# A change to a kernel

A Trainium2 kernel in Tile. Each change is traced through the code before it is run; then its result is given, and at the end why.

## The inputs

From the reference program:

~~~python
D_MODEL = 2048
BATCH = 1
SEQ = 256
DEPTH = 2
N_MIXERS = 2
N_HEADS = 16
HEAD_DIM = D_MODEL // N_HEADS
ROT_DIM = HEAD_DIM // 4
ROPE_THETA = 500000.0
EPS = 1e-6
A_KV_HEADS = 4
IDX_HEADS = 16
IDX_DIM = 64
IDX_ROT_DIM = IDX_DIM // 4
IDX_TOPK_MAX = 256
A_QBLOCK = 128
A_IN = N_HEADS * HEAD_DIM + 2 * A_KV_HEADS * HEAD_DIM + IDX_HEADS * IDX_DIM + IDX_DIM + IDX_HEADS
MOBA_BLOCK = 256
MOBA_TOPK = 3
B_QBLOCK = 32
B_IN = 3 * N_HEADS * HEAD_DIM
D_FF = -(-8 * D_MODEL // (3 * 256)) * 256
N_A = (DEPTH + 1) // 2
N_B = DEPTH // 2
kernel_name = "hybrid_dsa_moba_sandwich_adaln"
_drawn_inputs = setup_inputs
def setup_inputs(seed: int = 0) -> dict:
    key = jax.random.key(seed)
    ks = jax.random.split(key, 13)
    f32 = jnp.float32
    hd = N_HEADS * HEAD_DIM
    x = jax.random.normal(ks[0], (BATCH, SEQ, D_MODEL), f32)
    c = jax.random.normal(ks[1], (BATCH, D_MODEL), f32)
    start = jax.random.randint(ks[2], (BATCH, 1), 0, 4096, dtype=jnp.int32)
    positions = start + jnp.arange(SEQ, dtype=jnp.int32)[None, :]
    a_w_in = jax.random.normal(ks[3], (N_A, D_MODEL, A_IN), f32) * D_MODEL ** -0.5
    a_w_o = jax.random.normal(ks[4], (N_A, hd, D_MODEL), f32) * hd ** -0.5
    b_w_in = jax.random.normal(ks[5], (N_B, D_MODEL, B_IN), f32) * D_MODEL ** -0.5
    b_w_o = jax.random.normal(ks[6], (N_B, hd, D_MODEL), f32) * hd ** -0.5
    ada_w = jax.random.normal(ks[7], (DEPTH, D_MODEL, 6 * D_MODEL), f32) * (0.5 * D_MODEL ** -0.5)
    ada_b = jax.random.normal(ks[8], (DEPTH, 6 * D_MODEL), f32) * 0.01
    norm_g = 1.0 + 0.02 * jax.random.normal(ks[9], (DEPTH, 4, D_MODEL), f32)
    ffn_w_in = jax.random.normal(ks[10], (DEPTH, D_MODEL, 2 * D_FF), f32) * D_MODEL ** -0.5
    ffn_w_out = jax.random.normal(ks[11], (DEPTH, D_FF, D_MODEL), f32) * D_FF ** -0.5
    return {"x": x, "c": c, "positions": positions,
            "a_w_in": a_w_in, "a_w_o": a_w_o, "b_w_in": b_w_in, "b_w_o": b_w_o,
            "ada_w": ada_w, "ada_b": ada_b, "norm_g": norm_g,
            "ffn_w_in": ffn_w_in, "ffn_w_out": ffn_w_out}
def setup_inputs(seed=0):
    import zlib
    import numpy as np
    out = dict(_drawn_inputs(seed))
    spreads = {}
    factors = {}
    for name, (base, spread) in spreads.items():
        noise = np.random.default_rng([zlib.crc32(name.encode()), seed]).standard_normal(out[name].shape)
        drawn = base * np.exp(spread * noise) if base else spread * noise
        out[name] = __import__('jax').numpy.asarray(drawn.astype(out[name].dtype))
    for name, factor in factors.items():
        out[name] = (out[name] * factor).astype(out[name].dtype)
    return out
~~~

## The kernel

This version passes the check below.

~~~python
from contextlib import ExitStack
import numpy as np
import concourse.bass as bass
import concourse.tile as tile
from concourse import mybir
F32 = mybir.dt.float32
F32R = mybir.dt.float32r
I32 = mybir.dt.int32
AF = mybir.ActivationFunctionType
ALU = mybir.AluOpType
AX = mybir.AxisListType
D = 2048
S = 256
P = 128
KT = D // P
DEPTH = 2
N_HEADS = 16
HD = 128
ROT = 32
KV = 4
IH = 16
ID = 64
IROT = 16
TOPK = 64
DFF = 5632
FT = DFF // P
CUTS = (0, 8, 15, 22)
EPS = 1e-6
APART = 4
WARM = 10
THETA = 500000.0
QSCALE = float(HD ** -0.5)
ISCALE = float(IH ** -0.5 * ID ** -0.5)
NEG = -3.0e38
RS = 9.0 / 64.0
GONE = -3.4e38
TWO_PI_HI = 6.28125
TWO_PI_MID = float(np.float32(2 * np.pi - 6.28125).view(np.uint32).__and__(np.uint32(0xFFFFE000)).view(np.float32))
TWO_PI_LO = float(np.float32(2 * np.pi - 6.28125 - TWO_PI_MID))
INV_2PI = float(np.float32(1.0 / (2 * np.pi)))
ROUND_MAGIC = 12582912.0
PI_SAFE = 3.1415925
def trunk(ctx, tc, xT, xn, c, c_cols, pos, consts, mod_b, gains, ada, ada_rows, a_small, a_in, a_o, b_in, b_o, f_in, f_out, out):
    nc = tc.nc
    V, A, T, G = nc.vector, nc.scalar, nc.tensor, nc.gpsimd
    one = ctx.enter_context(tc.tile_pool(name="one", bufs=1))
    blk = ctx.enter_context(tc.tile_pool(name="blk", bufs=20))
    wp = ctx.enter_context(tc.tile_pool(name="wp", bufs=4))
    tmp = ctx.enter_context(tc.tile_pool(name="tmp", bufs=4))
    sm = ctx.enter_context(tc.tile_pool(name="sm", bufs=3))
    psum = ctx.enter_context(tc.tile_pool(name="psum", bufs=5, space=bass.MemoryType.PSUM))
    dram = ctx.enter_context(tc.tile_pool(name="dram", bufs=1, space=bass.MemoryType.DRAM))
    psum_a = ctx.enter_context(tc.tile_pool(name="psum_a", bufs=3, space=bass.MemoryType.PSUM))
    def big(dt=F32, shape=(P, 2, 512)):
        return blk.tile(list(shape), dt, tag="blk", name="blk")
    def t2(shape=(P, 2, 256), dt=F32):
        return tmp.tile(list(shape), dt, tag="t2", name="t2")
    def t1(w=S):
        return tmp.tile([P, w], F32, tag="t1", bufs=8, name="t1")
    def soft(shape):
        return tmp.tile(shape, F32, tag="soft", bufs=3, name="soft")
    def bank():
        return psum_a.tile([P, 512], F32, tag="bank", name="bank")
    def acc():
        return psum.tile([P, 512], F32, tag="acc", name="acc")
    c_b = one.tile([P, D], F32, name="c_b")
    c_row = wp.tile([P, D], F32, tag="ada", bufs=2, name="ada")
    nc.sync.dma_start(c_row[0:1, :], c)
    ones_m = one.tile([P, P], F32, name="ones_m")
    V.memset(ones_m, 1.0 / D)
    x_tile = one.tile([P, KT * S], F32, name="x")
    x = x_tile.rearrange("p (k s) -> p k s", k=KT)
    x_tok = x_tile.rearrange("p (t d) -> p t d", t=2)
    for j in range(0, KT, 4):
        nc.sync.dma_start(x[:, j:j + 4, :], xT[:, j:j + 4, :])
    for i in range(4):
        cb = acc()
        T.matmul(cb, ones_m[0:1, :], c_row[0:1, 512 * i:512 * i + 512], start=True, stop=True)
        A.activation(c_b[:, 512 * i:512 * i + 512], cb, AF.Silu, scale=float(D))
    modraw = one.tile([P, DEPTH * 6 * KT], F32, name="modraw")
    modlate = one.tile([P, 2 * KT], F32, name="modlate")
    def small_inputs():
        modb = one.tile([P, DEPTH * 6 * KT], F32, name="modb")
        nc.sync.dma_start(modb, mod_b)
        gain = one.tile([P, DEPTH * 4 * KT], F32, name="gain")
        nc.sync.dma_start(gain, gains)
        cst = one.tile([P, 4], F32, name="cst")
        nc.sync.dma_start(cst, consts)
        c_col = one.tile([P, KT], F32, name="c_col")
        nc.sync.dma_start(c_col, c_cols)
        A.activation(c_col, c_col, AF.Silu)
        return modb, gain, cst, c_col
    jp = t2((P, P))
    G.iota(jp, pattern=[[1, P]], base=0, channel_multiplier=-1, allow_small_or_imprecise_dtypes=True)
    ident = one.tile([P, P], F32, name="ident")
    V.tensor_scalar(ident, jp, 0.0, None, op0=ALU.is_equal)
    scaled_ident = one.tile([P, P], F32, name="scaled_ident")
    V.tensor_scalar(scaled_ident, ident, RS, None, op0=ALU.mult)
    tri1 = one.tile([P, S], F32, name="tri1")
    V.memset(tri1[:, :P], 0.0)
    tri = tri1[:, P:]
    V.tensor_scalar(tri, jp, 0.0, NEG, op0=ALU.is_gt, op1=ALU.mult)
    def rope_tables(col, cos_t, sin_t):
        posi = tmp.tile([P, S], I32, tag="t2", name="posi")
        nc.sync.dma_start(posi, pos.to_broadcast([P, S]))
        ang = t2((P, S))
        V.tensor_copy(ang, posi)
        V.tensor_scalar(ang, ang, cst[:, col:col + 1], None, op0=ALU.mult)
        n = t2((P, S))
        V.tensor_scalar(n, ang, INV_2PI, ROUND_MAGIC, op0=ALU.mult, op1=ALU.add)
        V.tensor_scalar(n, n, ROUND_MAGIC, None, op0=ALU.subtract)
        for part in (TWO_PI_HI, TWO_PI_MID, TWO_PI_LO):
            V.scalar_tensor_tensor(ang, n, -part, ang, op0=ALU.mult, op1=ALU.add)
        V.tensor_scalar(ang, ang, PI_SAFE, -PI_SAFE, op0=ALU.min, op1=ALU.max)
        A.activation(sin_t, ang, AF.Sin)
        A.activation(n, ang, AF.Sin, scale=0.5)
        V.tensor_mul(n, n, n)
        V.tensor_scalar(cos_t, n, -2.0, 1.0, op0=ALU.mult, op1=ALU.add)
        V.tensor_scalar(sin_t, sin_t, cst[:, col + 1:col + 2], None, op0=ALU.mult)
    def mod_col(layer, part, j):
        i = (layer * 6 + part) * KT + j
        return slice(i, i + 1)
    def ada_tile(layer, part, j):
        w = wp.tile([P, D], F32, tag="ada", bufs=2, name="ada")
        nc.sync.dma_start(w, ada[layer, part * KT + j])
        V.scalar_tensor_tensor(w, w, 1.0, c_b, op0=ALU.mult, op1=ALU.mult,
                               accum_out=modraw[:, mod_col(layer, part, j)])
    def ada_halves(part, j):
        for i, sums in enumerate((modraw, modlate)):
            w = big(F32, (P, D // 2))
            nc.sync.dma_start(w, ada[0, part * KT + j, :, i * (D // 2):(i + 1) * (D // 2)])
            V.scalar_tensor_tensor(w, w, 1.0, c_b[:, i * (D // 2):(i + 1) * (D // 2)], op0=ALU.mult, op1=ALU.mult,
                                   accum_out=sums[:, mod_col(0, part, j)])
    row_bank = []
    def ada_row_tile(layer, part, k):
        w = wp.tile([P, D], F32, tag="ada", bufs=2, name="ada")
        nc.sync.dma_start(w, ada_rows[k])
        if k == 0:
            row_bank.append(acc())
        b = row_bank[-1]
        for q in range(4):
            T.matmul(b[32 * q:32 * q + 32, :], c_col[:, k:k + 1].to_broadcast([P, 32]), w[:, 512 * q:512 * q + 512],
                     start=k == 0, stop=k == KT - 1, tile_position=(0, 32 * q))
        if k < KT - 1:
            return
        rows = t2((P, 512))
        A.activation(rows, b, AF.Copy)
        tb = bank()
        for i in range(4):
            T.transpose(tb[:, i * P:(i + 1) * P], rows[:, i * P:(i + 1) * P], ident)
        i = (layer * 6 + part) * KT
        V.tensor_copy(modraw[:, i:i + KT].rearrange("p (q i) -> p q i", q=4),
                      tb.rearrange("p (i q z) -> p q i z", i=4, q=4)[:, :, :, 0])
    class Pace:
        queue = []
        rate = 0.0
        due = 0.0
        ahead = False
    def ada_steps(n):
        for _ in range(min(n, len(Pace.queue))):
            fn, *args = Pace.queue.pop(0)
            fn(*args)
    def pace(parts, rate):
        assert not Pace.queue, len(Pace.queue)
        Pace.queue = [(ada_tile, layer_, p, j) for layer_, p in parts for j in range(KT)]
        Pace.rate, Pace.due = rate, 0.0
    def tick(dma):
        Pace.due += Pace.rate
        while Pace.due >= 1.0 and Pace.queue:
            Pace.due -= 1.0
            with tc.issue_after(dma.ins):
                ada_steps(1)
    def cols(t, layer, part, per):
        i = (layer * per + part) * KT
        return t[:, i:i + KT]
    def scale_cols(layer, part, norm):
        out = sm.tile([P, KT], F32, tag="cols", name="cols", bufs=8)
        V.tensor_add(out, cols(modraw, layer, part, 6), cols(modb, layer, part, 6))
        V.scalar_tensor_tensor(out, out, 1.0, cols(gain, layer, norm, 4), op0=ALU.add, op1=ALU.mult)
        return out
    def shift_cols(layer, part):
        out = sm.tile([P, KT], F32, tag="cols", name="cols", bufs=8)
        V.tensor_add(out, cols(modraw, layer, part, 6), cols(modb, layer, part, 6))
        return out
    def gate_cols(layer, part, norm):
        out = sm.tile([P, KT], F32, tag="cols", name="cols", bufs=8)
        V.tensor_add(out, cols(modraw, layer, part, 6), cols(modb, layer, part, 6))
        V.tensor_mul(out, out, cols(gain, layer, norm, 4))
        return out
    def row_of(col):
        b = bank()
        T.transpose(b[:KT, :P], col, ident)
        sb = sm.tile([KT, P], F32, tag="row", name="row", bufs=1)
        A.activation(sb, b[:KT, :P], AF.Copy, scale=RS)
        d = dram.tile([1, D], F32, tag="row", name="row_d", bufs=2)
        nc.sync.dma_start(d.rearrange("o (k p) -> (o k) p", p=P), sb)
        halves = [big(F32, (P, D // 2)) for _ in range(2)]
        for i, half in enumerate(halves):
            nc.sync.dma_start(half, d[:, i * (D // 2):(i + 1) * (D // 2)].to_broadcast([P, D // 2]))
        return [halves[g // 2][:, 512 * (g % 2):512 * (g % 2) + 512] for g in range(4)]
    def split(dst_hi, dst_lo, src):
        return A.activation(dst_hi, src, AF.Copy), V.tensor_sub(dst_lo, src, dst_hi)
    def load_split(src, kk, width, own=None, after=None):
        raw = wp.tile([P, kk, width], F32, tag="raw", bufs=5, name="raw")
        dma = nc.sync.dma_start(raw, src)
        if own == "blk":
            hi, lo = (big(F32R, (P, kk, width)) for _ in range(2))
        elif own == "ada":
            both = wp.tile([P, 2, kk, width], F32R, tag="ada", bufs=2, name="ada")
            hi, lo = both[:, 0], both[:, 1]
        else:
            hi = wp.tile([P, kk, width], F32R, tag="hi", bufs=4, name="hi")
            lo = wp.tile([P, kk, width], F32R, tag="lo", bufs=4, name="lo")
        if after:
            with tc.issue_after(after[0].ins):
                A.activation(hi, raw, AF.Copy)
            with tc.issue_after(after[1].ins):
                V.tensor_sub(lo, raw, hi)
        elif Pace.ahead:
            with tc.high_priority(offset=100):
                split(hi, lo, raw)
        else:
            split(hi, lo, raw)
        if not own and not after:
            tick(dma)
        return hi, lo
    class Group:
        def __init__(self, srcs, kk, widths, hs, half=False, new=acc, lone=False):
            self.srcs, self.kk, self.widths, self.hs, self.half = srcs, kk, widths, hs, half
            self.lone = lone
            if half and lone:
                self.acc = [new()[:, :S] for _ in widths]
            elif half:
                self.banks = [new() for _ in widths[::2]]
                self.acc = [self.banks[i // 2][:w, (i % 2) * S:(i % 2 + 1) * S] for i, w in enumerate(widths)]
            else:
                self.acc = [new() for _ in widths]
            self.nk = kk * len(srcs)
        def part(self, i, fs, hi, lo):
            def each():
                for f in fs:
                    o = sum(self.widths[:f])
                    for r in range(self.kk):
                        k = i * self.kk + r
                        yield f, self.acc[f], self.widths[f], k, self.hs(k), hi[:, r, o:o + self.widths[f]], lo[:, r, o:o + self.widths[f]]
            def wide(ends):
                for f, a, w, k, h, w_hi, _ in each():
                    if (k == self.nk - 1) == ends:
                        T.matmul(a[:w, :], w_hi, h, start=k == 0, stop=k == self.nk - 1)
            if self.half:
                for f, a, w, k, h, w_hi, w_lo in each():
                    first = k == 0 and (self.lone or f % 2 == 0)
                    T.matmul(a, w_hi, h[:, :S], start=first, stop=False, skip_group_check=True)
                    T.matmul(a, w_hi, h[:, S:], start=False, stop=False, skip_group_check=True)
                for f, a, w, k, h, w_hi, w_lo in each():
                    T.matmul(a, w_lo, h[:, :S], start=False, stop=k == self.nk - 1, skip_group_check=True)
                return
            wide(False)
            for f, a, w, k, h, _, w_lo in each():
                T.matmul(a[:w, S:], w_lo, h[:, :S], start=False, stop=False)
            wide(True)
        def load(self, i, own=None, after=None):
            return load_split(self.srcs[i], self.kk, sum(self.widths), own, after)
        def step(self, i, halves=None):
            hi, lo = halves or self.load(i)
            self.part(i, range(len(self.widths)), hi, lo)
        def run(self, apart=1):
            n = len(self.srcs) - apart
            for i in range(n):
                self.step(i)
            last = [load_split(self.srcs[i], self.kk, sum(self.widths)) for i in range(n, n + apart)]
            for f in range(len(self.widths)):
                for i, (hi, lo) in enumerate(last):
                    self.part(n + i, [f], hi, lo)
            return self
    def evac(dst, g, f, scale=1.0):
        a, w = g.acc[f], g.widths[f]
        if g.half:
            A.activation(dst, a, AF.Copy, scale=scale)
            return
        r = t1()
        A.activation(r[:w], a[:w, S:], AF.Copy, scale=scale)
        if scale == 1.0:
            V.tensor_add(dst, a[:w, :S], r[:w])
        else:
            V.scalar_tensor_tensor(dst, a[:w, :S], scale, r[:w], op0=ALU.mult, op1=ALU.add)
    class TokenGroup:
        def __init__(self, srcs, kk, hs, new=(acc, acc)):
            self.srcs, self.kk, self.hs = srcs, kk, hs
            self.accs = [f() for f in new]
            self.nk = kk * len(srcs)
        def load(self, i, own=None, after=None):
            return load_split(self.srcs[i], self.kk, 512, own, after)
        def part(self, i, ts, hi, lo):
            for t in ts:
                for r in range(self.kk):
                    k = i * self.kk + r
                    h = self.hs(k)
                    for c in (0, S):
                        T.matmul(self.accs[t], h[:, c + t * P:c + (t + 1) * P], hi[:, r, :],
                                 start=k == 0 and c == 0, stop=False)
            for t in ts:
                for r in range(self.kk):
                    k = i * self.kk + r
                    T.matmul(self.accs[t], self.hs(k)[:, t * P:(t + 1) * P], lo[:, r, :],
                             start=False, stop=k == self.nk - 1)
        def step(self, i, halves=None):
            hi, lo = halves or self.load(i)
            self.part(i, range(2), hi, lo)
        def run(self, apart=0, waiting=()):
            n = len(self.srcs) - apart
            for i in range(n):
                self.step(i)
                while i == 1 and waiting:
                    waiting.pop(0)()
            self.left = [(i, *self.load(i)) for i in range(n, len(self.srcs))]
            return self
        def close(self, t):
            for i, hi, lo in self.left:
                self.part(i, [t], hi, lo)
        def warm(self, other, n):
            i, hi, _ = self.left[-1]
            for r in range(n):
                T.matmul(other.accs[0], self.hs(i * self.kk)[:, :P], hi[:, 0, :], start=True, stop=True)
        def out(self):
            v = big()
            for t in range(2):
                A.activation(v[:, t, :], self.accs[t], AF.Copy)
            return v
    def rsqrt_cols(v, n=2):
        y = sm.tile([P, n], F32, tag="ny", name="ny", bufs=5)
        z = sm.tile([P, n], F32, tag="nu", name="nu")
        m = sm.tile([P, n], F32, tag="nm", name="nm")
        V.tensor_scalar(y.bitcast(I32), v.bitcast(I32), -0.5, 1597463007.0, op0=ALU.mult, op1=ALU.add)
        V.tensor_scalar(m, v, RS, None, op0=ALU.mult)
        for w in (v, m):
            for t in range(n):
                c = slice(t, t + 1)
                V.scalar_tensor_tensor(z[:, c], y[:, c], w[:, c], y[:, c], op0=ALU.mult, op1=ALU.mult)
            V.scalar_tensor_tensor(z, z, -10.0 / 3.0, z, op0=ALU.add, op1=ALU.mult)
            end = V.scalar_tensor_tensor(y, z, 5.0, y, op0=ALU.add, op1=ALU.mult)
        return y, end
    def by_token(y):
        rb = bank()
        for t in range(2):
            T.matmul(rb[:, t * P:(t + 1) * P], y[:, t:t + 1].to_broadcast([P, P]), scaled_ident, start=True, stop=True)
        r = tmp.tile([P, S], F32, tag="r", bufs=1, name="r")
        A.activation(r, rb[:, :S], AF.Copy)
        return r
    def pick(ps, i):
        return ps.rearrange("p (t c) -> p t c", t=4)[:, 2 * i:2 * i + 2, 0]
    def sum_rows(ps, i, sq, start=True, stop=True):
        for t in range(2):
            T.matmul(ps[:, (2 * i + t) * P:(2 * i + t + 1) * P], sq[:, t * P:(t + 1) * P], ones_m,
                     start=start and t == 0, stop=stop and t == 1, skip_group_check=True)
    def bc(r, n):
        return r[:, None, :].to_broadcast([P, n, S])
    def x_norm():
        ps = bank()
        for j in range(0, KT, 2):
            sq = t2()
            A.activation(sq, x[:, j:j + 2, :], AF.Square)
            V.tensor_add(sq[:, 0, :], sq[:, 0, :], sq[:, 1, :])
            sum_rows(ps, 0, sq[:, 0, :], j == 0, j == KT - 2)
        v = sm.tile([P, 2], F32, tag="x2", bufs=1, name="x2")
        V.tensor_scalar(v, pick(ps, 0), EPS, None, op0=ALU.add)
        return by_token(rsqrt_cols(v)[0]), v
    class Tail:
        def __init__(self, g_c, x2=None):
            self.row, self.x2, self.y = row_of(g_c), x2, None
            self.st = sm.tile([P, 6, 4], F32, tag="st", name="st", bufs=2)
            self.r1, self.r2 = [None] * 2, [None] * 2
        def take(self, g, grp, ts=(0, 1), kept=None):
            if self.y is None:
                self.y = kept or []
            if len(self.y) == g:
                self.y.append(big())
            for t in ts:
                self.one(g, t, grp.accs[t], kept)
            if g == 2:
                n = 2 if self.x2 is None else 6
                self.three = sm.tile([P, 6], F32, tag="three", name="three", bufs=2)
                V.tensor_reduce(self.three[:, :n], self.st[:, :n, 0:3], axis=AX.X, op=ALU.add)
                V.tensor_scalar(self.three[:, 0:2], self.three[:, 0:2], D * EPS, None, op0=ALU.add)
        def one(self, g, t, y, kept):
            out = self.y[g][:, t, :]
            if kept:
                s = t2((P, 512))
                V.tensor_add(s, y, out)
                y = s
            sums = [self.st[:, 2 * i + t, g:g + 1] for i in range(3)]
            A.activation(t2((P, 512)), y, AF.Square, accum_out=sums[0])
            V.tensor_mul(out, y, self.row[g])
            if self.x2 is not None:
                V.scalar_tensor_tensor(t2((P, 512)), out, 1.0, x_tok[:, t, 512 * g:512 * g + 512], op0=ALU.mult,
                                       op1=ALU.mult, accum_out=sums[1])
                A.activation(t2((P, 512)), out, AF.Square, accum_out=sums[2])
        def total(self, i, t, scale):
            v = sm.tile([P, 1], F32, tag="tot%d" % i, name="tot")
            n = 2 * i + t
            V.tensor_scalar(v, self.st[:, n, 3:4], self.three[:, n:n + 1], scale, op0=ALU.add, op1=ALU.mult)
            return v
        def norms(self, t):
            r1, end = rsqrt_cols(self.total(0, t, 1.0 / D), 1)
            self.r1[t] = r1
            if self.x2 is None:
                return end
            xy, gg = self.total(1, t, 2.0 / D), self.total(2, t, 1.0 / D)
            v = sm.tile([P, 1], F32, tag="nv", name="nv")
            V.scalar_tensor_tensor(v, gg, r1, xy, op0=ALU.mult, op1=ALU.add)
            V.scalar_tensor_tensor(v, v, r1, self.x2[:, t:t + 1], op0=ALU.mult, op1=ALU.add)
            V.tensor_scalar(v, v, EPS, None, op0=ALU.max)
            self.r2[t], end = rsqrt_cols(v, 1)
            return end
        def add_to_x(self, t, f, w):
            xs = x_tok[:, t, f:f + w]
            y = self.y[f // 512][:, t, f % 512:f % 512 + w]
            V.scalar_tensor_tensor(xs, y, self.r1[t], xs, op0=ALU.mult, op1=ALU.add)
            return xs
        def finish(self, grp, kept):
            n = 2
            grp.close(0)
            self.take(3, grp, [0], kept)
            end = self.norms(0)
            grp.close(1)
            sums = [acc() for _ in range(n)]
            for g in range(n):
                T.matmul(sums[g], ident, x_tok[:, 1, 512 * g:512 * g + 512], start=True, stop=False)
            with tc.issue_after(end.ins):
                self.take(3, grp, [1], kept)
                self.norms(1)
            for t in range(2):
                if t:
                    diag = t1()[:, :P]
                    V.tensor_scalar(diag, ident, self.r1[1], None, op0=ALU.mult)
                for g in range(4):
                    xs = x_tok[:, t, 512 * g:512 * g + 512]
                    if t and g < n:
                        T.matmul(sums[g], diag, self.y[g][:, t, :], start=False, stop=True)
                        A.activation(xs, sums[g], AF.Copy)
                    else:
                        self.add_to_x(t, 512 * g, 512)
                    nc.sync.dma_start(out[t * P:(t + 1) * P, 512 * g:512 * g + 512], xs)
    def cross(tail, last, kept, a_c, s_c, groups, squares):
        h = []
        gs = groups(lambda k: h[k // 2][:, k % 2, :])
        halves = [[g.load(jj, own=own) for g in gs] for jj, own in enumerate(("ada", "blk"))]
        a_r = sm.tile([P, KT], F32, tag="cols", name="cols", bufs=8)
        V.tensor_scalar(a_r, a_c, RS, None, op0=ALU.mult)
        scaled = {}
        def unit(jj, t):
            w = 256 if jj < 2 else 512
            if w == 256 or jj % 2 == 0:
                xs = tail.add_to_x(t, 256 * jj, w)
                scaled[t] = t1() if w == 256 else t2((P, 512))
                A.activation(scaled[t], xs, AF.Copy, scale=tail.r2[t])
            b = bank()
            for i in range(2):
                c = P * i + (256 * jj) % w
                T.transpose(b[:, i * P:(i + 1) * P], scaled[t][:, c:c + P], ident)
            if t == 0:
                h.append(big(F32R))
            f = t1().rearrange("p (i s) -> p i s", i=2)
            c, d = (slice(2 * jj + i, 2 * jj + i + 1) for i in range(2))
            V.tensor_scalar(f[:, 0, :], b[:, :P], a_r[:, c], s_c[:, c], op0=ALU.mult, op1=ALU.add)
            A.activation(f[:, 1, :], b[:, P:2 * P], AF.Identity, scale=a_r[:, d], bias=s_c[:, d])
            return split(h[jj][:, :, t * P:(t + 1) * P], h[jj][:, :, S + t * P:S + (t + 1) * P], f)
        def parts(jj, t):
            for g, hl in zip(gs, halves[jj]):
                g.part(jj, [t], *hl)
        last.close(0)
        tail.take(3, last, [0], kept)
        end = tail.norms(0)
        unit(0, 0)
        last.close(1)
        last.warm(gs[0], WARM)
        with tc.issue_after(end.ins):
            tail.take(3, last, [1], kept)
        unit(1, 0)
        parts(0, 0)
        parts(1, 0)
        end = tail.norms(1)
        after = unit(0, 1)
        with tc.issue_after(end.ins):
            unit(1, 1)
        parts(0, 1)
        parts(1, 1)
        for jj in range(2, KT // 2):
            halves.append([g.load(jj, after=after if jj == 2 else None) for g in gs])
            with tc.issue_after(end.ins):
                for t in range(2):
                    unit(jj, t)
            for t in range(2):
                parts(jj, t)
        x2 = None
        if squares:
            sx = sm.tile([P, 2, 4], F32, tag="sx", name="sx", bufs=1)
            for t in range(2):
                for g in range(4):
                    A.activation(t2((P, 512)), x_tok[:, t, 512 * g:512 * g + 512], AF.Square, accum_out=sx[:, t, g:g + 1])
            x2 = sm.tile([P, 2], F32, tag="x2", bufs=1, name="x2")
            V.tensor_reduce(x2, sx, axis=AX.X, op=ALU.add)
            V.tensor_scalar(x2, x2, 1.0 / D, EPS, op0=ALU.mult, op1=ALU.add)
        return h, gs, x2
    SWAP16 = [(i + 16) % 32 for i in range(32)]
    SWAP8 = [(i + 8) % 16 if i < 16 else i for i in range(32)]
    def rope_heads(t):
        q, s, u = t1(), t1(), t1()
        for j in range(4):
            A.activation(q[ROT * j:ROT * (j + 1), :], t[0:ROT, j, :], AF.Copy)
        V.stream_shuffle(out=s, in_=q, mask=SWAP16)
        V.tensor_mul(s, s, sin_q)
        V.tensor_mul(u, q, cos_q)
        V.tensor_add(u, u, s)
        for j in range(4):
            A.activation(t[0:ROT, j, :], u[ROT * j:ROT * (j + 1), :], AF.Copy)
    def rope_index(t, m):
        s = t2()[:, :m, :]
        V.stream_shuffle(out=s, in_=t, mask=SWAP8)
        V.tensor_mul(s, s, bc(sin_i, m))
        u = t2()[:, :m, :]
        V.tensor_mul(u, t, bc(cos_i, m))
        V.tensor_add(t, u, s)
    def attend(q, v, heads, o_tiles, mask0, mask1):
        o_tiles += [big(F32R) for _ in range(2)]
        first = bank()
        for n, (qi, kt, vc, h) in enumerate(heads):
            T.matmul(first[:, n * P:(n + 1) * P], q[:, qi, 0:P], kt[:, 0:P], start=True, stop=True)
        second = []
        for half in range(2):
            b = bank()
            for n in range(2):
                qi, kt, vc, h = heads[2 * half + n]
                T.matmul(b[:, n * S:(n + 1) * S], q[:, qi, P:2 * P], kt, start=True, stop=True)
            second.append(b)
        def softmax(ps, m, width, mask):
            p = soft([P, m, width])
            mx = sm.tile([P, m], F32, tag="mx", name="mx")
            rs = sm.tile([P, m], F32, tag="rs", name="rs")
            for i in range(m):
                V.tensor_tensor_reduce(p[:, i, :], ps[:, i * width:(i + 1) * width], mask, 1.0, NEG, ALU.add, ALU.max,
                                       mx[:, i:i + 1])
            V.tensor_scalar(mx, mx, -1.0, None, op0=ALU.mult)
            for i in range(m):
                A.activation(p[:, i, :], p[:, i, :], AF.Exp, bias=mx[:, i:i + 1], accum_out=rs[:, i:i + 1])
            V.reciprocal(rs, rs)
            for i in range(m):
                A.activation(p[:, i, :], p[:, i, :], AF.Copy, scale=rs[:, i:i + 1])
            return p
        p0 = softmax(first, 4, P, mask0)
        for half in range(2):
            p1 = softmax(second[half], 2, S, mask1)
            for n in range(2):
                qi, kt, vc, h = heads[2 * half + n]
                pt = bank()
                T.transpose(pt[:, 0:P], p0[:, 2 * half + n, :], ident)
                T.transpose(pt[:, P:2 * P], p1[:, n, 0:P], ident)
                T.transpose(pt[:, 2 * P:3 * P], p1[:, n, P:2 * P], ident)
                ps = tmp.tile([P, 3 * P], F32, tag="pT", bufs=2, name="pT")
                A.activation(ps, pt[:, :3 * P], AF.Copy)
                o = bank()
                T.matmul(o[:, 0:S], v[:, 0, vc], ps[:, 0:S], start=True, stop=False)
                T.matmul(o[:, P:S], v[:, 1, vc], ps[:, S:S + P], start=False, stop=True)
                dst = o_tiles[h // 2]
                split(dst[:, h % 2, :S], dst[:, h % 2, S:], o[:, :S])
    def ffn_groups(layer, which):
        return lambda hs: [TokenGroup([f_in[layer, n, i] for i in range(KT // 2)], 2, hs) for n in which]
    def activate(grp, act):
        uts = []
        for t in range(2):
            gt, ut = t1(), t1()
            A.activation(gt, grp.accs[t][:, 256:], AF.Silu)
            V.tensor_mul(ut, grp.accs[t][:, :256], gt)
            uts.append(ut)
        def turn():
            b = bank()
            for t in range(2):
                for i in range(2):
                    T.transpose(b[:, i * S + t * P:i * S + (t + 1) * P], uts[t][:, i * P:(i + 1) * P], ident)
            split(act[:, :, :S], act[:, :, S:], b.rearrange("p (i s) -> p i s", i=2))
        return turn
    def ffn(layer, h, first, tail):
        hs = lambda k: h[k // 2][:, k % 2, :]
        ready = list(first)
        parts = list(zip(CUTS, CUTS[1:]))
        kept = []
        for n, (start, end) in enumerate(parts):
            acts, waiting = [], []
            for i in range(start, end):
                grp = ready.pop(0) if ready else ffn_groups(layer, [i])(hs)[0].run(waiting=waiting)
                acts.append(big(F32R))
                waiting.append(activate(grp, acts[-1]))
            ends = n == len(parts) - 1
            if ends:
                tail = tail()
            for g in range(4):
                grp = TokenGroup([f_out[layer, g, i] for i in range(start, end)], 2,
                                 lambda k: acts[k // 2][:, k % 2, :]).run(APART if ends and g == 3 else 0, waiting)
                if ends and g < 3:
                    tail.take(g, grp, kept=kept)
                elif not ends:
                    if n == 0:
                        kept.append(big())
                    for t in range(2):
                        if n == 0:
                            A.activation(kept[g][:, t, :], grp.accs[t], AF.Copy)
                        else:
                            V.tensor_add(kept[g][:, t, :], grp.accs[t], kept[g][:, t, :])
        return tail, grp, kept
    def ada_in(jj):
        for j in (2 * jj, 2 * jj + 1):
            for p in (1, 0):
                ada_halves(p, j)
    ada_in(0)
    modb, gain, cst, c_col = small_inputs()
    r, x2 = x_norm()
    cos_q = one.tile([P, S], F32, name="cos_q")
    sin_q = one.tile([P, S], F32, name="sin_q")
    h = []
    hs = lambda k: h[k // 2][:, k % 2, :]
    grp_i = [Group([a_in[n, i] for i in range(8)], 2, [P] * 4, hs, half=True) for n in range(2)]
    grp_k = Group([a_in[2, i] for i in range(8)], 2, [P] * 4, hs, half=True, new=bank)
    grp_v = TokenGroup([a_in[3, i] for i in range(8)], 2, hs, (acc, bank))
    qi_t = [big(F32, (P, 4, S)) for _ in range(2)]
    for jj in range(KT // 2):
        if jj == 2:
            rope_tables(0, cos_q, sin_q)
        if jj == 5:
            index = big(F32, (P, 4, S))
            cos_i, sin_i = index[:, 0, :], index[:, 1, :]
            rope_tables(2, cos_i, sin_i)
        if jj < KT // 2 - 1:
            ada_in(jj + 1)
        j = 2 * jj
        a_c = sm.tile([P, 2], F32, tag="ac", name="ac")
        s_c = sm.tile([P, 2], F32, tag="sc", name="sc")
        cs = slice(KT + j, KT + j + 2)
        V.tensor_add(a_c, modraw[:, cs], modb[:, cs])
        V.tensor_add(s_c, modraw[:, j:j + 2], modb[:, j:j + 2])
        V.tensor_add(a_c, a_c, modlate[:, cs])
        V.tensor_add(s_c, s_c, modlate[:, j:j + 2])
        V.scalar_tensor_tensor(a_c, a_c, 1.0, gain[:, j:j + 2], op0=ALU.add, op1=ALU.mult)
        ht = big(F32R)
        f = t2()
        V.tensor_mul(f, x[:, j:j + 2, :], bc(r, 2))
        for i in range(2):
            A.activation(f[:, i, :], f[:, i, :], AF.Identity, scale=a_c[:, i:i + 1], bias=s_c[:, i:i + 1])
        split(ht[:, :, :S], ht[:, :, S:], f)
        h.append(ht)
        for g in grp_i:
            g.step(jj)
        grp_k.step(jj)
        grp_v.step(jj)
    for i in range(4):
        evac(qi_t[0][:, i, :], grp_i[0], i)
    grp_s = Group([a_small[i] for i in range(2)], 8, [ID + IH], hs, half=True)
    for i in range(2):
        grp_s.step(i)
    Pace.ahead = True
    pace([(0, 4), (0, 3)], 0.75)
    rows = [(ada_row_tile, 0, 2, k) for k in range(KT)]
    Pace.queue = [t for i in range(4) for t in Pace.queue[2 * i:2 * i + 2] + rows[4 * i:4 * i + 4]] + Pace.queue[8:]
    Pace.due = 5.0
    ada_steps(3)
    ki_t = t2()[:, 0:1, :]
    sw = t1()
    evac(sw[0:ID + IH], grp_s, 0)
    nc.sync.dma_start(ki_t[0:ID, 0, :], sw[0:ID])
    nc.sync.dma_start(ki_t[ID:2 * ID, 0, :], sw[0:ID])
    rope_index(ki_t, 1)
    wi_ps = bank()
    for t in range(2):
        T.transpose(wi_ps[:, t * IH:(t + 1) * IH], sw[ID:ID + IH, t * P:(t + 1) * P], ident[ID:ID + IH, ID:ID + IH])
    wi = sm.tile([P, 2 * IH], F32, tag="wi", bufs=1, name="wi")
    A.activation(wi, wi_ps[:, :2 * IH], AF.Copy, scale=ISCALE)
    for n in range(2):
        for i in range(4):
            if n:
                evac(qi_t[n][:, i, :], grp_i[n], i)
        for i in (0, 2):
            rope_index(qi_t[n][:, i:i + 2, :], 2)
    k_t = big(F32, (P, 4, S))
    for i in range(4):
        evac(k_t[:, i, :], grp_k, i)
    v_t = grp_v.out()
    masks = []
    for t in range(2):
        width = (t + 1) * P
        isc = index[:, 2 + t, :width]
        for quad in range(IH // 4):
            for i in range(2):
                b = bank()
                for n in range(2):
                    pair = 2 * quad + n
                    T.matmul(b[:, n * width:(n + 1) * width],
                             qi_t[pair // 4][i * ID:(i + 1) * ID, pair % 4, t * P:(t + 1) * P],
                             ki_t[i * ID:(i + 1) * ID, 0, :width], start=True, stop=True)
                rl = t2((P, 2, width))
                A.activation(rl, b[:, :2 * width].rearrange("p (m w) -> p m w", m=2), AF.Relu)
                for n in range(2):
                    col = t * IH + 2 * (2 * quad + n) + i
                    if quad == 0 and i == 0 and n == 0:
                        V.tensor_scalar(isc, rl[:, 0, :], wi[:, col:col + 1], None, op0=ALU.mult)
                    else:
                        V.scalar_tensor_tensor(isc, rl[:, n, :], wi[:, col:col + 1], isc, op0=ALU.mult, op1=ALU.add)
        V.tensor_add(isc[:, t * P:], isc[:, t * P:], tri)
        for _ in range(TOPK // 8):
            m8 = sm.tile([P, 8], F32, tag="m8", name="m8")
            V.max(out=m8, in_=isc)
            V.match_replace(out=isc, in_to_replace=m8, in_values=isc, imm_value=GONE)
        V.tensor_scalar(isc, isc, -3.35e38, NEG, op0=ALU.is_gt, op1=ALU.mult)
        V.tensor_tensor(isc[:, t * P:], isc[:, t * P:], tri, op=ALU.min)
        masks.append(isc)
    for t in range(2):
        nc.sync.dma_start(x_tok[:, t, :], xn[t * P:(t + 1) * P, :])
    rope_heads(k_t)
    o_t = []
    for hg in range(4):
        q_t = big(F32, (P, 4, S))
        g = Group([a_in[4 + hg, i] for i in range(8)], 2, [P] * 4, hs, half=True).run()
        for i in range(4):
            evac(q_t[:, i, :], g, i, QSCALE)
        rope_heads(q_t)
        attend(q_t, v_t,
               [(i, k_t[:, hg, :], slice(hg * HD, (hg + 1) * HD), 4 * hg + i) for i in range(4)],
               o_t, *masks)
    def out_proj(w, o_t, tail):
        for g in range(4):
            grp = TokenGroup([w[g, i] for i in range(8)], 2, lambda k: o_t[k // 2][:, k % 2, :]).run(APART if g == 3 else 0)
            if g < 3:
                tail.take(g, grp)
        return tail, grp, None
    Pace.ahead = False
    Pace.rate = 0.5
    end = out_proj(a_o, o_t, Tail(gate_cols(0, 2, 1), x2))
    h, first, x2 = cross(*end, scale_cols(0, 4, 2), shift_cols(0, 3), ffn_groups(0, (0, 1)), True)
    pace([(0, 5), (1, 1), (1, 0), (1, 2)], 0.36)
    end = ffn(0, h, first, lambda: Tail(gate_cols(0, 5, 3), x2))
    def b_group(n, hs, new=acc):
        return Group([b_in[n, i] for i in range(8)], 2, [P] * 4, hs, new=new)
    def v_groups(which):
        return lambda hs: [TokenGroup([b_in[8 + n, i] for i in range(8)], 2, hs) for n in which]
    h, first, x2 = cross(*end, scale_cols(1, 1, 0), shift_cols(1, 0), v_groups((0, 1)), True)
    hs = lambda k: h[k // 2][:, k % 2, :]
    pace([(1, 4), (1, 3)], 0.5)
    o_t = []
    v_ready = [g.out() for g in first]
    for hg in range(4):
        k_t = big(F32, (P, 4, S))
        q_t = big(F32, (P, 4, S))
        g = b_group(4 + hg, hs).run()
        for i in range(4):
            evac(k_t[:, i, :], g, i)
        rope_heads(k_t)
        g = b_group(hg, hs).run()
        for i in range(4):
            evac(q_t[:, i, :], g, i, QSCALE)
        rope_heads(q_t)
        v_t = v_ready.pop(0) if v_ready else v_groups([hg])(hs)[0].run().out()
        attend(q_t, v_t,
               [(i, k_t[:, i, :], slice(i * HD, (i + 1) * HD), 4 * hg + i) for i in range(4)],
               o_t, tri, tri1)
    end = out_proj(b_o, o_t, Tail(gate_cols(1, 2, 1), x2))
    h, first, _ = cross(*end, scale_cols(1, 4, 2), shift_cols(1, 3), ffn_groups(1, (0, 1)), False)
    pace([(1, 5)], 0.12)
    tail, last, kept = ffn(1, h, first, lambda: Tail(gate_cols(1, 5, 3)))
    tail.finish(last, kept)
def _chunks(w, kk=2):
    k, n = w.shape
    return np.ascontiguousarray(w.reshape(k // (P * kk), kk, P, n // 512, 512).transpose(3, 0, 2, 1, 4))
def _columns(v):
    return np.ascontiguousarray(v.reshape(-1, P).T)
def _constants():
    out = np.zeros((P, 4), np.float32)
    def fill(col, base, half):
        f = np.float32(THETA) ** (-np.arange(half, dtype=np.float32) / np.float32(half))
        out[base:base + half, col] = f
        out[base + half:base + 2 * half, col] = f
        out[base:base + half, col + 1] = -1.0
        out[base + half:base + 2 * half, col + 1] = 1.0
    for n in range(P // ROT):
        fill(0, ROT * n, ROT // 2)
    fill(2, 0, IROT // 2)
    fill(2, ID, IROT // 2)
    return out
def kernel(x, c, positions, a_w_in, a_w_o, b_w_in, b_w_o, ada_w, ada_b, norm_g, ffn_w_in, ffn_w_out):
    import concourse.bacc as bacc
    from concourse.bass_utils import run_bass_kernel_spmd
    x, c, positions, a_w_in, a_w_o, b_w_in, b_w_o, ada_w, ada_b, norm_g, ffn_w_in, ffn_w_out = (
        np.asarray(v) for v in
        (x, c, positions, a_w_in, a_w_o, b_w_in, b_w_o, ada_w, ada_b, norm_g, ffn_w_in, ffn_w_out))
    aw = a_w_in[0]
    n_q, n_kv, n_qi = N_HEADS * HD, KV * HD, IH * ID
    q0, k0, v0, i0 = 0, n_q, n_q + n_kv, n_q + 2 * n_kv
    ki0 = i0 + n_qi
    a_in = _chunks(np.concatenate([aw[:, i0:ki0], aw[:, k0:v0], aw[:, v0:i0], aw[:, q0:k0]], axis=1))
    a_small = np.ascontiguousarray(aw[:, ki0:ki0 + ID + IH].reshape(2, 8, P, ID + IH).transpose(0, 2, 1, 3))
    f_in = []
    for l in range(DEPTH):
        u = ffn_w_in[l][:, :DFF].reshape(D, DFF // 256, 1, 256)
        g = ffn_w_in[l][:, DFF:].reshape(D, DFF // 256, 1, 256)
        f_in.append(_chunks(np.concatenate([u, g], axis=2).reshape(D, 2 * DFF)))
    f_out = [_chunks(ffn_w_out[l]) for l in range(DEPTH)]
    arrays = {
        "xT": np.ascontiguousarray(x[0].T.reshape(KT, P, S).transpose(1, 0, 2)),
        "xn": np.ascontiguousarray(x[0]),
        "c": np.ascontiguousarray(c),
        "c_cols": _columns(c),
        "pos": np.ascontiguousarray(positions),
        "consts": _constants(),
        "mod_b": _columns(ada_b),
        "gains": _columns(norm_g),
        "ada": np.ascontiguousarray(ada_w.transpose(0, 2, 1)).reshape(DEPTH, 6 * KT, P, D),
        "ada_rows": np.ascontiguousarray(ada_w[0].reshape(KT, P, 6, D)[:, :, 2, :]),
        "a_small": a_small,
        "a_in": a_in,
        "a_o": _chunks(a_w_o[0]),
        "b_in": _chunks(b_w_in[0]),
        "b_o": _chunks(b_w_o[0]),
        "f_in": np.stack(f_in),
        "f_out": np.stack(f_out),
    }
    nc = bacc.Bacc("TRN2", target_bir_lowering=False, num_devices=1)
    args = [nc.dram_tensor(n, a.shape, mybir.dt.from_np(a.dtype), kind="ExternalInput").ap() for n, a in arrays.items()]
    out = nc.dram_tensor("out", (S, D), F32, kind="ExternalOutput").ap()
    with tile.TileContext(nc) as tc, ExitStack() as ctx:
        trunk(ctx, tc, *args, out)
    r = run_bass_kernel_spmd(nc, [arrays], core_ids=[0])
    return np.asarray(r.results[0]["out"])[None]
~~~

## The check

Each version is built for the chip and then run in the instruction-level simulator with its race detector on. The run must end, and the outputs must be finite and agree with the reference within bounds. A version can fail by a data race, a semaphore race, a deadlock, NaN or inf, wrong values, a read of memory that it has not written, or a refusal by the build. The simulator fills memory that was never written with NaN and refuses most reads of bytes that still belong to an earlier tile. Tile gives a tile its slot at its first write; tiles of one tag take their slots in the order in which the code first writes them, while other ready work may be reordered; a deadlock over slots is found when the kernel is built.

## Change 1, to the kernel above

~~~diff
--- before.py
+++ after.py
@@ -1,4 +1,5 @@
 from contextlib import ExitStack
+from functools import cached_property
 import numpy as np
 import concourse.bass as bass
 import concourse.tile as tile
@@ -156,6 +157,7 @@
         rate = 0.0
         due = 0.0
         ahead = False
+        held = False
     def ada_steps(n):
         for _ in range(min(n, len(Pace.queue))):
             fn, *args = Pace.queue.pop(0)
@@ -221,7 +223,7 @@
                 split(hi, lo, raw)
         else:
             split(hi, lo, raw)
-        if not own and not after:
+        if not Pace.held:
             tick(dma)
         return hi, lo
     class Group:
@@ -286,9 +288,11 @@
             V.scalar_tensor_tensor(dst, a[:w, :S], scale, r[:w], op0=ALU.mult, op1=ALU.add)
     class TokenGroup:
         def __init__(self, srcs, kk, hs, new=(acc, acc)):
-            self.srcs, self.kk, self.hs = srcs, kk, hs
-            self.accs = [f() for f in new]
+            self.srcs, self.kk, self.hs, self.new = srcs, kk, hs, new
             self.nk = kk * len(srcs)
+        @cached_property
+        def accs(self):
+            return [f() for f in self.new]
         def load(self, i, own=None, after=None):
             return load_split(self.srcs[i], self.kk, 512, own, after)
         def part(self, i, ts, hi, lo):
@@ -372,9 +376,7 @@
             self.r1, self.r2 = [None] * 2, [None] * 2
         def take(self, g, grp, ts=(0, 1), kept=None):
             if self.y is None:
-                self.y = kept or []
-            if len(self.y) == g:
-                self.y.append(big())
+                self.y = kept or [big() for _ in range(4)]
             for t in ts:
                 self.one(g, t, grp.accs[t], kept)
             if g == 2:
@@ -441,10 +443,13 @@
                     else:
                         self.add_to_x(t, 512 * g, 512)
                     nc.sync.dma_start(out[t * P:(t + 1) * P, 512 * g:512 * g + 512], xs)
-    def cross(tail, last, kept, a_c, s_c, groups, squares):
+    def ahead(groups):
         h = []
         gs = groups(lambda k: h[k // 2][:, k % 2, :])
-        halves = [[g.load(jj, own=own) for g in gs] for jj, own in enumerate(("ada", "blk"))]
+        Pace.held = True
+        return h, gs, [[g.load(jj, own=own) for g in gs] for jj, own in enumerate(("ada", "blk"))]
+    def cross(tail, last, kept, first, a_c, s_c, squares):
+        h, gs, halves = first
         a_r = sm.tile([P, KT], F32, tag="cols", name="cols", bufs=8)
         V.tensor_scalar(a_r, a_c, RS, None, op0=ALU.mult)
         scaled = {}
@@ -476,20 +481,21 @@
         last.warm(gs[0], WARM)
         with tc.issue_after(end.ins):
             tail.take(3, last, [1], kept)
-        unit(1, 0)
+        before = unit(1, 0)
         parts(0, 0)
         parts(1, 0)
         end = tail.norms(1)
         after = unit(0, 1)
         with tc.issue_after(end.ins):
-            unit(1, 1)
+            before = [before, unit(1, 1)]
         parts(0, 1)
         parts(1, 1)
         for jj in range(2, KT // 2):
+            Pace.held = jj == 2
             halves.append([g.load(jj, after=after if jj == 2 else None) for g in gs])
-            with tc.issue_after(end.ins):
-                for t in range(2):
-                    unit(jj, t)
+            for t in range(2):
+                with tc.issue_after(before[t][1].ins):
+                    before[t] = unit(jj, t)
             for t in range(2):
                 parts(jj, t)
         x2 = None
@@ -579,7 +585,7 @@
                     T.transpose(b[:, i * S + t * P:i * S + (t + 1) * P], uts[t][:, i * P:(i + 1) * P], ident)
             split(act[:, :, :S], act[:, :, S:], b.rearrange("p (i s) -> p i s", i=2))
         return turn
-    def ffn(layer, h, first, tail):
+    def ffn(layer, h, first, tail, groups=None):
         hs = lambda k: h[k // 2][:, k % 2, :]
         ready = list(first)
         parts = list(zip(CUTS, CUTS[1:]))
@@ -594,6 +600,8 @@
             if ends:
                 tail = tail()
             for g in range(4):
+                if ends and g == 3 and groups:
+                    then = ahead(groups)
                 grp = TokenGroup([f_out[layer, g, i] for i in range(start, end)], 2,
                                  lambda k: acts[k // 2][:, k % 2, :]).run(APART if ends and g == 3 else 0, waiting)
                 if ends and g < 3:
@@ -606,7 +614,7 @@
                             A.activation(kept[g][:, t, :], grp.accs[t], AF.Copy)
                         else:
                             V.tensor_add(kept[g][:, t, :], grp.accs[t], kept[g][:, t, :])
-        return tail, grp, kept
+        return tail, grp, kept, groups and then
     def ada_in(jj):
         for j in (2 * jj, 2 * jj + 1):
             for p in (1, 0):
@@ -724,23 +732,25 @@
         attend(q_t, v_t,
                [(i, k_t[:, hg, :], slice(hg * HD, (hg + 1) * HD), 4 * hg + i) for i in range(4)],
                o_t, *masks)
-    def out_proj(w, o_t, tail):
+    def out_proj(w, o_t, tail, groups):
         for g in range(4):
+            if g == 3:
+                first = ahead(groups)
             grp = TokenGroup([w[g, i] for i in range(8)], 2, lambda k: o_t[k // 2][:, k % 2, :]).run(APART if g == 3 else 0)
             if g < 3:
                 tail.take(g, grp)
-        return tail, grp, None
+        return tail, grp, None, first
     Pace.ahead = False
-    Pace.rate = 0.5
-    end = out_proj(a_o, o_t, Tail(gate_cols(0, 2, 1), x2))
-    h, first, x2 = cross(*end, scale_cols(0, 4, 2), shift_cols(0, 3), ffn_groups(0, (0, 1)), True)
+    Pace.rate = 0.7
+    end = out_proj(a_o, o_t, Tail(gate_cols(0, 2, 1), x2), ffn_groups(0, (0, 1)))
+    h, first, x2 = cross(*end, scale_cols(0, 4, 2), shift_cols(0, 3), True)
     pace([(0, 5), (1, 1), (1, 0), (1, 2)], 0.36)
-    end = ffn(0, h, first, lambda: Tail(gate_cols(0, 5, 3), x2))
+    def v_groups(which):
+        return lambda hs: [TokenGroup([b_in[8 + n, i] for i in range(8)], 2, hs) for n in which]
+    end = ffn(0, h, first, lambda: Tail(gate_cols(0, 5, 3), x2), v_groups((0, 1)))
     def b_group(n, hs, new=acc):
         return Group([b_in[n, i] for i in range(8)], 2, [P] * 4, hs, new=new)
-    def v_groups(which):
-        return lambda hs: [TokenGroup([b_in[8 + n, i] for i in range(8)], 2, hs) for n in which]
-    h, first, x2 = cross(*end, scale_cols(1, 1, 0), shift_cols(1, 0), v_groups((0, 1)), True)
+    h, first, x2 = cross(*end, scale_cols(1, 1, 0), shift_cols(1, 0), True)
     hs = lambda k: h[k // 2][:, k % 2, :]
     pace([(1, 4), (1, 3)], 0.5)
     o_t = []
@@ -760,10 +770,10 @@
         attend(q_t, v_t,
                [(i, k_t[:, i, :], slice(i * HD, (i + 1) * HD), 4 * hg + i) for i in range(4)],
                o_t, tri, tri1)
-    end = out_proj(b_o, o_t, Tail(gate_cols(1, 2, 1), x2))
-    h, first, _ = cross(*end, scale_cols(1, 4, 2), shift_cols(1, 3), ffn_groups(1, (0, 1)), False)
+    end = out_proj(b_o, o_t, Tail(gate_cols(1, 2, 1), x2), ffn_groups(1, (0, 1)))
+    h, first, _ = cross(*end, scale_cols(1, 4, 2), shift_cols(1, 3), False)
     pace([(1, 5)], 0.12)
-    tail, last, kept = ffn(1, h, first, lambda: Tail(gate_cols(1, 5, 3)))
+    tail, last, kept, _ = ffn(1, h, first, lambda: Tail(gate_cols(1, 5, 3)))
     tail.finish(last, kept)
 def _chunks(w, kk=2):
     k, n = w.shape
~~~

### Trace

1. Hunks in order.
- Import of `cached_property`.
- `Pace.held = False` added.
- `load_split` ticks on `not Pace.held` instead of `not own and not after`; touches the ada queue and tag "ada" (2 slots).
- `TokenGroup.accs` created at first use; tags "acc" (5 banks), "bank" (3).
- `Tail.take` calls all four `big()` at once; tag "blk" (20 slots).
- New `ahead`: loads chunk 0 of two groups into "ada", chunk 1 into "blk" (4 tiles), sets `Pace.held = True`.
- `cross`: units jj≥2 issue after `before[t][1]`; `Pace.held = jj == 2`.
- `ffn` and `out_proj` call `ahead` before g == 3.
- `Pace.rate` 0.5 to 0.7; call sites rearranged.

2. Does the first ada queue drain before `scale_cols(0, 4, 2)` reads `modraw`? The queue holds 32 + 16 = 48 entries; `ada_steps(3)` leaves 45, due 5.0. Attention A makes 4 × 8 = 32 ticks at 0.75, total 5 + 24 = 29 pops, leaving 16 with due 0. In `out_proj`, g = 0..2 give 24 ticks; g = 3 is held. 24 × 0.7 = 16.8, so 16 pops, the last at tick 23 (16.1). The margin exceeds float rounding. The queue is empty and parts 4 and 3 are written before the read.

3. Second queue, `pace([(0,5),(1,1),(1,0),(1,2)], 0.36)`: 64 entries. `cross` ends at jj = 7 with `held` False, and its ticks at jj = 3..7 met an empty queue; `pace` resets due. Loads in `ffn(0)`: part 0 has 6 fresh groups × 8 = 48 plus 4 × 8 = 32, total 80; part 1 has 56 + 28 = 84; part 2 has 56 before `tail()`. At 220 ticks, 79 pops are due; 64 are reached at tick 178. `gate_cols(0,5,3)` needs only the first 16. Drained well before `ahead`.

4. Third queue: 32 entries at 0.5 need 64 ticks. Attention B loads 4 × 16 + 2 × 8 = 80. Drained before `out_proj(b_o)`. Fourth queue: 16 at 0.12 need 134 ticks, 220 are available, and `groups` is None there, so `held` is never set. `groups and then` short-circuits on None, leaving `then` unread. All `assert not Pace.queue` hold.

5. Tag "ada" deadlock? `ahead` takes both slots with `both`, released only after `parts(0, 1)` in `cross`. A later `ada_tile` would have to wait for those. By steps 2 to 4 the queues are empty at each `ahead`, and the last `w` tiles before it are released by their own `scalar_tensor_tensor`. The next "ada" tile comes after `pace`, following `cross`. No cycle.

6. Tag "raw" (5 slots): the four `ahead` loads are released by their `split`, which needs the "ada" and "blk" slots. The g == 3 loads now queue behind them. So the two chunk-1 `raw` tiles are released only with four free "blk" slots, which step 7 to 9 count.

7. "blk" at `out_proj(a_o)`, g = 3. Live: `o_t` 8, `row_of` halves 2, `y[0..2]` 3 = 13. The old `h` (8), `k_t`, `v_t`, `index`, `q_t` have last readers in attention and do not depend on later work. `ahead` adds 4: 17. `y[3]` gets its slot at `take(3, last, [0])`: 18. `h[0]` at `unit(0, 0)`: 19, while `last.close(1)` may still hold the last four `o_t`; the first four (`o_t[0..3]`) are freed by the steps i = 0..3 of g = 3. Peak at most 19 of 20. The same count holds at `out_proj(b_o)`.

8. "blk" at `ffn(0)`, last part. `acts` for 15..21: 7 tiles; `kept` 4; halves 2; `h` 8 freed after the last f_in group. During the f_in phase: h 8 + kept 4 + acts up to 7 = 19, as in the passing code; `row_of` halves wait until `h` is released by group 21's matmuls. At g = 3: 7 + 4 + 2 + 4 = 17, `self.y = kept` adds none. Then `h[0]` 18, with `acts[0..2]` freed by `run(APART)` steps (7 − 4 = 3). It fits.

9. Growth in `cross`: y 4, chunk-1 halves 4, rows 2, h up to 8 = 18 at most, `o_t` freed after `close(1)` and `warm`; the chunk-1 halves free after `parts(1, 1)`. Unchanged from the earlier structure and below 20.

10. Eager `big()` for y: `y[0..3]` are created before the `ahead` tiles, but `y[3]` is first written after them. Slots come at first write and in write order, so the order is y0, y1, y2, hi/lo × 4, y3, h0. In the passing code y3's tile call followed the four loads; the write order was also hi/lo before y3, since `cross` loaded first. An early tile call holds no slot. Closed by that rule.

11. Tag "acc" with lazy creation. `ahead` calls only `load`, which does not touch `accs`. g = 3's accs are created at its first `part`: A, B. In `cross`, `last.warm(gs[0], WARM)` touches `other.accs[0]`, creating gs[0]'s pair C, D; `parts(0, 0)` creates gs[1]'s E, F. First writes: C at warm, E at `parts(0,0)`, D and F at `parts(0,1)`. A is released by `take(3, last, [0])`, B by `take(3, last, [1])`, both before D. Live at most C, E, D, F plus B = 5. In `ffn`, the next group needs `activate` of the ready ones, which is issued earlier. `warm` writes C with start and stop; the real group restarts with `start=k == 0 and c == 0`, clearing the bank's `has_written` bits, so its first matmul overwrites what `warm` left. `grp_v` uses `(acc, bank)` lazily, first written in `step(0)` after the others, as before.

12. `cached_property` on a local class has an instance dict; `self.accs` works. `hs` closes over the list `h` from `ahead`, which `cross` appends to; the same object is returned.

13. `issue_after` edges. `before = unit(1, 0)` is the `split` pair; `[1]` is the `V.tensor_sub`. Then `before = [before, unit(1, 1)]` indexes by t. Each edge points at an instruction traced earlier, so vector instructions of `unit(jj, t)` follow those of `unit(jj-1, t)`. Removed: the edge to `end` of `norms(1)` for t = 0 units. `unit(jj, 0)` uses `r1[0]`, `r2[0]`, tracked as data. It may now run before `norms(1)`. Can it hold slots that `norms(1)` needs? Writes of "t1", "t2", "bank", "blk" keep code order: `unit(2,0)`'s `t2` comes after `take`'s, its `bank` after `unit(1,1)`'s. `add_to_x` updates x_tok token 0 only, after `one` read it. `scaled[t]` pairs jj even and odd unchanged. No cycle, no stale read.

14. `after=after if jj == 2` unchanged; jj == 2 held matches the former no-tick, jj ≥ 3 ticks as before. "hi"/"lo" 4 slots: the `left` four of `last` are consumed by `close`, before jj = 2 loads need them. No pool sizes change, so space is the same.

15. Weighing. No certain fault was found. The riskiest new access is `ahead` taking both "ada" slots and four "blk" slots before g == 3, with the queue frozen. It is closed by `Pace.rate = 0.7` (16.8 ≥ 16 pops) and by the peak of 19 of 20 "blk" slots. A slot deadlock in the scheduler is the remaining possible failure. The forecast is a pass.

Verdict before the run: it passes the check (chance of passing: 72 in 100).

### Result

The version passed the check.

## Why change 1 passed

A near version deadlocked:

~~~text
DeadlockException: Deadlock detected!
Tile ada_3866 (needed by I-3867, InstDMACopy from kernel.py::126) is waiting for a slot of tag 'ada' (without tag= or offset=, a tile's tag is its name) of pool 'wp' (bufs=2); all of that tag's slots are held by ada_3820, ada_3825.
Tile raw_4309 (needed by I-4310, InstDMACopy from kernel.py::206) is waiting for a slot of tag 'raw' (without tag= or offset=, a tile's tag is its name) of pool 'wp' (bufs=5); all of that tag's slots are held by raw_4191, raw_4197, raw_4250, raw_4256, raw_4303.
If the tiles on a line above must be live at the same time, raise bufs= for their tag or give some of them another tag.
[cut]
~~~

From that version to this one:

~~~diff
--- before.py
+++ after.py
@@ -158,4 +158,5 @@
         due = 0.0
         ahead = False
+        held = False
     def ada_steps(n):
         for _ in range(min(n, len(Pace.queue))):
@@ -223,5 +224,5 @@
         else:
             split(hi, lo, raw)
-        if not own and not after:
+        if not Pace.held:
             tick(dma)
         return hi, lo
@@ -446,4 +447,5 @@
         h = []
         gs = groups(lambda k: h[k // 2][:, k % 2, :])
+        Pace.held = True
         return h, gs, [[g.load(jj, own=own) for g in gs] for jj, own in enumerate(("ada", "blk"))]
     def cross(tail, last, kept, first, a_c, s_c, squares):
@@ -490,4 +492,5 @@
         parts(1, 1)
         for jj in range(2, KT // 2):
+            Pace.held = jj == 2
             halves.append([g.load(jj, after=after if jj == 2 else None) for g in gs])
             for t in range(2):
@@ -739,5 +742,5 @@
         return tail, grp, None, first
     Pace.ahead = False
-    Pace.rate = 0.5
+    Pace.rate = 0.7
     end = out_proj(a_o, o_t, Tail(gate_cols(0, 2, 1), x2), ffn_groups(0, (0, 1)))
     h, first, x2 = cross(*end, scale_cols(0, 4, 2), shift_cols(0, 3), True)
~~~

The risk is tag "ada", `bufs=2`. `ahead` fills both slots with `both` before g == 3, and they free only after `parts(0, 1)`. The rule is the check's: slots go in write order, so a later "ada" tile waits for those two.

The first queue holds 48 − 3 − 29 = 16 entries at `out_proj(a_o)`. In the near version, `Pace.rate = 0.5` pops 12 in the 24 ticks of g = 0..2. The 8 loads of g == 3 still tick and pop 4 `ada_tile` calls, part 3, columns 12..15. These wait for a slot. `shift_cols(0, 3)` reads their sums, `unit(0, 0)` needs `s_c`, and `parts` needs `h[0]`: a cycle. Line 126 of the near version is the DMA in `ada_tile`, so ada_3866 is such a tile; ada_3820 and ada_3825, which hold both slots, are the two `both` tiles, and raw_4309 (line 206, the load in `load_split`) is a downstream wait. Found while building, it gives no program.

`Pace.rate = 0.7` closes it: the 16th pop falls at tick 23 (16.1), before `ahead`. `Pace.held = True` with `if not Pace.held` bars ticks behind `ahead`, but every queue is already empty there. Alone, at 0.5, it would leave 4 columns unwritten at the read (not run). In the original kernel these loads stood in `cross`, after those pops.

On a chip. No chip run of this version is shown, and a pass in the simulator leaves that open.

The trace in hindsight. Steps 2 and 5 decided it: 16 entries left, the last pop at tick 23, both "ada" slots taken only with an empty queue. The tick counts 220, 178, 80 and 134 recount correctly.

Step 8 is false in "acts up to 7 = 19" and "`row_of` halves wait until `h` is released". The seventh act is first written by its `turn`, which runs in the next `run`, after `tail()` and after group 21's matmuls. Beside `h` 8 and `kept` 4 stand at most 6 acts, 18 tiles; the two halves make 20 and fit. Step 15's "peak of 19 of 20" therefore holds only between `ahead` and the end of `cross`; inside `ffn` the tag can reach 20.

The result settles step 15's open doubt of a slot deadlock. No step rested on left-out lines.

To carry over. When a prefetch that takes every slot of a tag is moved earlier, count by hand whether any paced queue still writes a tile of that tag afterwards, and whether the prefetch's readers depend on that tile's result.
